# A change to a kernel

A Trainium2 kernel in raw Bass. Each change is traced through the code before it is run; then its result is given, and at the end why.

## The inputs

From the reference program:

~~~python
D_MODEL = 1024
BATCH = 1
SEQ = 2048
DEPTH = 2
DEC_BATCH = 8
DEC_SEQ = 4
PAST_LEN = 4096
PAGE_SIZE = 128
HEAD_DIM = 128
H_A = 4
H_B = 4
H_C = 4
H_D = 4
W_A = H_A * HEAD_DIM
W_B = H_B * HEAD_DIM
W_C = H_C * HEAD_DIM
W_D = H_D * HEAD_DIM
CONV_W = 4
CHUNK = 64
Q_BLOCK = 128
D_BRANCHES = ((128, 1), (512, 4), (2048, 16))
D_WIN_MAX = 2048
RET_DECAY_EXP0 = 5.0
ALIBI_MAX_BIAS = 8.0
FORGET_BIAS_INIT = 3.0
EPS = 1e-6
N_EVEN = (DEPTH + 1) // 2
N_ODD = DEPTH // 2
EVEN_SPLITS = (W_A, W_A, W_A, W_A, H_A, H_A, W_B, W_B, W_B, W_B)
ODD_SPLITS = (W_C, W_C, W_C, W_C, H_C, W_D, W_D, W_D, W_D)
EVEN_IN = 4 * W_A + 2 * H_A + 4 * W_B
ODD_IN = 4 * W_C + H_C + 4 * W_D
kernel_name = 'hybrid_deltanet_retention_fox_dilated_step'
F32 = jnp.float32
~~~

The reference program's inputs, by name, type and shape:

~~~text
x_prompt: float32 [1, 2048, 1024]
x_sample: float32 [8, 4, 1024]
cache_fox_k: float32 [320, 1, 128, 4, 128]
cache_fox_v: float32 [320, 1, 128, 4, 128]
cache_fox_logf: float32 [320, 1, 128, 4]
page_table: int32 [8, 32]
cache_win_k: float32 [1, 8, 2048, 4, 128]
cache_win_v: float32 [1, 8, 2048, 4, 128]
state_delta: float32 [1, 8, 4, 128, 128]
state_delta_conv: float32 [1, 8, 3, 1536]
state_ret: float32 [1, 8, 4, 128, 128]
norm_even: float32 [1, 1024]
w_in_even: float32 [1, 1024, 4104]
conv_w: float32 [1, 4, 1536]
a_log: float32 [1, 4]
dt_bias: float32 [1, 4]
a_norm: float32 [1, 128]
b_norm: float32 [1, 512]
w_out_even: float32 [1, 1024, 1024]
norm_odd: float32 [1, 1024]
w_in_odd: float32 [1, 1024, 4100]
c_q_norm: float32 [1, 128]
c_k_norm: float32 [1, 128]
f_bias: float32 [1, 4]
d_q_norm: float32 [1, 128]
d_k_norm: float32 [1, 128]
w_out_odd: float32 [1, 1024, 1024]
~~~

## The kernel

This version passes the check below. Parts that the changes do not touch are left out, as marked.

~~~python
from contextlib import ExitStack
import numpy as np
import concourse.bass as bass
from concourse import mybir
from concourse.alu_op_type import AluOpType as ALU
F32 = mybir.dt.float32
I32 = mybir.dt.int32
ACT = mybir.ActivationFunctionType
X = mybir.AxisListType.X
P = 128
D_MODEL = 1024
KT = D_MODEL // P
# ... lines 13 to 21 left out
HD = H * P
G = 4
PAGE = 128
NPG = 32
NPHYS = 320
WBUF = 2048
WT = 7
# ... lines 29 to 36 left out
def shape_constants():
# ... lines 38 to 61 left out
    c["page_reset"] = np.broadcast_to((np.arange(H * NPG) % NPG != 0)[None, :], (P, H * NPG))
# ... lines 63 to 89 left out
    for h in range(H):
# ... lines 91 to 95 left out
        ds = s[None, :] - s[:, None]
        ret[h, :TS, 258:290] = np.where(same & (ds >= 0), np.exp(np.maximum(ds, 0) * lg[h]) * SCALE, 0)
# ... lines 98 to 108 left out
def repeat(ap, axis, n):
    ap = ap.unsqueeze(axis)
    shape = list(ap.shape)
    shape[axis] = n
    return ap.broadcast_to(shape)
def clear(nc, sems):
    with nc.Block() as block:
        @block.gpsimd
        def _(pool):
            for s in sems:
                pool.sem_clear(s)
class Chip:
    pass
def load_tokens(nc, k, io):
    with ExitStack() as c:
        sem = lambda n: c.enter_context(nc.semaphore(n))
        const_loaded, vec_loaded = sem("const_loaded"), sem("vec_loaded")
        x_loaded = [sem("x_loaded0"), sem("x_loaded1")]
        rows_loaded, rows_turned, rows_copied = sem("rows_loaded"), sem("rows_turned"), sem("rows_copied")
        x_turned, left_copied, right_copied = sem("x_turned"), sem("left_copied"), sem("right_copied")
# ... lines 129 to 131 left out
        vectors = [(k.g_even, io.norm_even[0].rearrange("(k p) -> p k", p=P)),
# ... lines 133 to 139 left out
                   (k.pages, io.page_table.rearrange("b n -> (b n)").unsqueeze(0))]
# ... lines 141 to 188 left out
    clear(nc, [const_loaded, vec_loaded, *x_loaded, rows_loaded, rows_turned, rows_copied, x_turned, left_copied, right_copied])
def token_norms(nc, k, layer):
    with ExitStack() as c:
        sem = lambda n: c.enter_context(nc.semaphore(f"{n}_{layer}"))
        squared, summed, logged, rooted = sem("squared"), sem("summed"), sem("logged"), sem("rooted")
# ... lines 194 to 215 left out
    clear(nc, [squared, summed, logged, rooted])
def row_gates_even(nc, k, io):
    with ExitStack() as c:
        sem = lambda n: c.enter_context(nc.semaphore(n))
        w_loaded, w_zero, w_scaled = sem("gw_loaded"), sem("gw_zero"), sem("gw_scaled")
        row_ready, row_taken = sem("row_ready"), sem("row_taken")
        a_step, d_step = sem("gate_act"), sem("gate_dve")
        turned, cols_ready, stored = sem("gates_turned"), sem("gate_cols"), sem("g_stored")
# ... lines 224 to 296 left out
    clear(nc, [w_loaded, w_zero, w_scaled, row_ready, row_taken, a_step, d_step, turned, cols_ready, stored])
def head_weights(k, io, branch, h, w_loaded, w_scaled):
# ... lines 299 to 302 left out
    def sync(sp):
        for m in range(4):
            sp.dma_start(k.w[:, :, m * P:(m + 1) * P], wv[:, :, bass.ds(h * P + offs[m], P)]).then_inc(w_loaded, 16)
# ... lines 306 to 310 left out
def first_weights(nc, k, io, branch):
    with nc.semaphore(f"w_loaded_{branch}0") as w_loaded, nc.semaphore(f"w_scaled_{branch}0") as w_scaled:
# ... lines 313 to 320 left out
        clear(nc, [w_loaded, w_scaled])
def project_head(nc, k, io, c, branch, h, dst):
    sem = lambda n: c.enter_context(nc.semaphore(f"{n}_{branch}"))
    w_loaded, w_scaled, proj_ready, proj_taken = sem("w_loaded"), sem("w_scaled"), sem("proj_ready"), sem("proj_taken")
# ... lines 325 to 352 left out
class Order:
    def __init__(self, eng, sem):
        self.eng, self.sem, self.n = eng, sem, 0
    def after(self, ins):
        ins.then_inc(self.sem, 1)
        self.n += 1
        self.eng.wait_ge(self.sem, self.n)
def head_A(nc, k, io, h):
    with ExitStack() as c:
        sbuf = lambda n, s: c.enter_context(nc.sbuf_tensor(n, s, F32))[:]
        sem = lambda n: c.enter_context(nc.semaphore(n))
# ... lines 364 to 391 left out
        s = {n: sem(n) for n in names}
# ... lines 393 to 397 left out
        def _(sp):
            sp.dma_start(g_row, io.scr_g[bass.ds(h, 1), :].broadcast_to([P, NT])).then_inc(s["g_loaded"], 16)
            sp.wait_ge(s["conv_out"], 1)
            for m in range(3):
                col = bass.ds(h * P + m * HD, P)
# ... lines 403 to 406 left out
            sp.dma_start(S0, io.state_delta[0, :, bass.ds(h, 1), :, :].rearrange("b o k v -> k (b o) v")).then_inc(s["s_loaded"], 16)
            sp.wait_ge(s["s_kept"], TILES)
            sp.dma_start(io.out_delta_prompt[0, 0, bass.ds(h, 1)].rearrange("o k v -> (o k) v"), S[:, TILES % 2, :]).then_inc(s["out_stored"], 16)
            sp.wait_ge(s["sn_kept"], 1)
            sp.dma_start(io.out_delta_sample[0, :, bass.ds(h, 1), :, :].rearrange("b o k v -> k (b o) v"), S0).then_inc(s["out_stored"], 16)
# ... lines 412 to 414 left out
            sp.dma_start(io.scr_o[bass.ds(h, 1)].rearrange("o p n -> (o p) n"), O).then_inc(s["out_stored"], 16)
# ... lines 416 to 547 left out
        def _(dve):
            d = Order(dve, s["dve_order"])
            for m in range(3):
                dve.memset(raw[:, m, 0:3], 0.0)
                last = dve.tensor_copy(raw[:, m, 3 + T:].rearrange("p (b r) -> p b r", r=7)[:, :, 0:3],
                                       k.conv_cols[:, bass.ds(h + m * H, 1), 0:24].rearrange("p o (b r) -> p (o b) r", r=3))
            d.after(last)
            cw = k.cw_head
            for m in range(3):
                last = dve.tensor_copy(cw[:, m, :], k.conv_cols[:, bass.ds(h + m * H, 1), 24:28].rearrange("p o r -> p (o r)"))
            d.after(last)
            d.after(dve.tensor_copy(hcol[:, 0:2, :], k.gate_cols[:, :, bass.ds(h, 1), :].rearrange("p u o t -> p u (o t)")))
# ... lines 560 to 722 left out
        def _(act):
            a = Order(act, s["act_order"])
            for b in (h, h + H):
                for dst, src in ((io.out_win_k_sample, io.cache_win_k), (io.out_win_v_sample, io.cache_win_v)):
                    act.dma_start(dst[0, bass.ds(b, 1), 0:WBUF - L].rearrange("b (g r) h d -> (b g) (r h d)", g=28),
                                  src[0, bass.ds(b, 1), L:WBUF].rearrange("b (g r) h d -> (b g) (r h d)", g=28)).then_inc(k.windows_shifted, 16)
# ... lines 729 to 767 left out
    clear(nc, w_sems + list(s.values()))
def head_B(nc, k, io, h):
    with ExitStack() as c:
        sbuf = lambda n, s: c.enter_context(nc.sbuf_tensor(n, s, F32))[:]
        sem = lambda n: c.enter_context(nc.semaphore(n))
# ... lines 773 to 786 left out
        s = {n: sem(n) for n in names}
# ... lines 788 to 790 left out
        def _(sp):
            sp.dma_start(ret, io.c_ret[bass.ds(h, 1)].rearrange("o p n -> (o p) n")).then_inc(s["ret_loaded"], 16)
            sp.dma_start(R0, io.state_ret[0, :, bass.ds(h, 1), :, :].rearrange("b o k v -> k (b o) v")).then_inc(s["r0_loaded"], 16)
# ... lines 794 to 796 left out
            sp.dma_start(io.out_ret_prompt[0, 0, bass.ds(h, 1)].rearrange("o k v -> (o k) v"), R[:, TILES % 2, :]).then_inc(s["stored_b"], 16)
            sp.wait_ge(s["rn_kept"], 1)
            sp.dma_start(io.out_ret_sample[0, :, bass.ds(h, 1), :, :].rearrange("b o k v -> k (b o) v"), R0).then_inc(s["stored_b"], 16)
            sp.wait_ge(s["post_b"], 1)
            sp.dma_start(io.scr_o[bass.ds(h + H, 1)].rearrange("o p n -> (o p) n"), O).then_inc(s["stored_b"], 16)
# ... lines 802 to 856 left out
        def _(dve):
            d = Order(dve, s["order_b"])
            dve.memset(R[:, 0, :], 0.0)
            dve.tensor_copy(bn, k.b_norm[:, bass.ds(h, 1)])
# ... lines 861 to 924 left out
    clear(nc, w_sems + list(s.values()))
def output_projection(nc, k, io, layer):
    with ExitStack() as c:
        sem = lambda n: c.enter_context(nc.semaphore(f"{n}_{layer}"))
        wout = c.enter_context(nc.sbuf_tensor(f"wout{layer}", [P, KT, D_MODEL], F32))[:]
        o = k.big[:, 0:2 * KT * CH].rearrange("p (s k n) -> p s k n", s=2, k=KT)
        wo_loaded, o_loaded = sem("wo_loaded"), [sem("o_loaded0"), sem("o_loaded1")]
        y_made, y_added = sem("y_made"), sem("y_added")
# ... lines 933 to 962 left out
    clear(nc, [wo_loaded, *o_loaded, y_made, y_added])
def row_gates_odd(nc, k, io):
    with ExitStack() as c:
        sem = lambda n: c.enter_context(nc.semaphore(n))
        w_loaded, w_scaled = sem("fw_loaded"), sem("fw_scaled")
        row_ready, row_taken = sem("f_row_ready"), sem("f_row_taken")
        a_step, d_step = sem("f_act"), sem("f_dve")
        turned, cols_ready, stored = sem("f_turned"), sem("f_cols"), sem("f_stored")
# ... lines 971 to 1027 left out
    clear(nc, [w_loaded, w_scaled, row_ready, row_taken, a_step, d_step, turned, cols_ready, stored])
def head_attention(nc, k, io, h, branch):
    with ExitStack() as c:
        sbuf = lambda n, s: c.enter_context(nc.sbuf_tensor(f"{n}{branch}", s, F32))[:]
        sem = lambda n: c.enter_context(nc.semaphore(f"{n}_{branch}"))
# ... lines 1033 to 1052 left out
        s = {n: sem(n) for n in names}
# ... lines 1054 to 1064 left out
        def _(sp):
            src = io.scr_f[bass.ds(h, 1), :].broadcast_to([P, T]) if fox else io.c_window[bass.ds(h, 1)].rearrange("o p n -> (o p) n")
# ... lines 1067 to 1071 left out
            for dst, ap in ((kout, ktok), (vout, vtok)):
                sp.dma_start(dst[:, bass.ds(h, 1), :].rearrange("(t p) o d -> p t (o d)", p=P), ap[:, 0:TILES, :]).then_inc(s["stored"], 16)
            if fox:
                for dst, ap in ((ks, ktok), (vs, vtok)):
                    sp.dma_start(dst[:, bass.ds(h, 1), :].rearrange("t o d -> t (o d)"), ap[0:TS, TILES, :]).then_inc(s["stored"], 16)
            else:
                for dst, ap in ((io.out_win_k_sample, ktok), (io.out_win_v_sample, vtok)):
                    for b in range(B):
                        sp.dma_start(dst[0, b, WBUF - L:WBUF, bass.ds(h, 1), :].rearrange("l o d -> l (o d)"), ap[b * L:(b + 1) * L, TILES, :]).then_inc(s["stored"], 16)
            sp.wait_ge(s["o_done"], TILES)
            sp.dma_start(io.scr_o[bass.ds(h + (0 if fox else H), 1)].rearrange("o p n -> (o p) n")[:, 0:T], O[:, 0:T]).then_inc(s["stored"], 16)
# ... lines 1083 to 1160 left out
        def _(dve):
# ... lines 1162 to 1179 left out
            for which, src in ((0, Q[:, 0, T:NT]), (1, Q[:, 1, T:NT]), (2, Q[:, 3, T:NT])):
                dve.tensor_copy(keep[:, which, bass.ds(h, 1), :].rearrange("p o t -> p (o t)"), src)
            dve.tensor_copy((k.foxv if fox else k.winv)[:, bass.ds(h, 1), :].rearrange("t o d -> t (o d)"), vtok[0:TS, TILES, :])
# ... lines 1183 to 1210 left out
                        dve.wait_ge(s["recip_ready"], i)
                        dve.wait_ge(s["o_made"], i)
                        dve.tensor_scalar(otok[:, (i - 1) % 2, :], k.ps[6 + (i - 1) % 2][:, 0:P], stat[:, (i - 1) % 3, 2:3], None,
                                          ALU.mult).then_inc(s["otok_ready"], 1)
                    if step == 2 and i:
                        dve.wait_ge(s["o_turned"], i)
                        dve.tensor_tensor(O[:, (i - 1) * P:i * P], k.ps[6 + (i - 1) % 2][:, P:2 * P], Q[:, 3, (i - 1) * P:i * P],
                                          ALU.mult).then_inc(s["o_done"], 1)
                if i + 2 < TILES:
                    maximum(i + 2)
        @block.scalar
        def _(act):
            act.wait_ge(w_sems[3], NC)
            act.activation(Q[:, 3, :], Q[:, 3, :], ACT.Silu).then_inc(s["gate_done"], 1)
            for m in range(2):
                act.wait_ge(w_sems[3], (m + 2) * NC)
                act.activation(squares[m], Q[:, m, :], ACT.Square).then_inc(s["sq_done"], 1)
                act.wait_ge(s["ss_done"], m + 1)
                for n in range(NC):
                    act.activation(squares[m][:, n * CH:(n + 1) * CH], k.ps[SUMS + n][:, 0:CH], ACT.Ln, bias=k.eps, scale=1.0 / P).then_inc(s["ln_done"], 1)
                act.wait_ge(s["ln_done"], (m + 1) * NC)
                act.activation(squares[m], squares[m], ACT.Exp, scale=-0.5).then_inc(s["root_done"], 1)
            def soft(i):
                n = (i + 1) * P
                act.wait_ge(s["max_ready"], i + 1)
                act.activation(slots[i % 3][:, 0:n], slots[i % 3][:, 0:n], ACT.Exp, bias=stat[:, i % 3, 0:1],
                               accum_out=stat[:, i % 3, 1:2]).then_inc(s["exp_done"], 1)
            soft(0)
            for i in range(TILES):
                if i + 1 < TILES:
                    soft(i + 1)
                for ch in range(2, n_chunks[i]):
                    at = first[i] + ch
                    n = in_chunk(i, ch) * P
                    act.wait_ge(s["wt_made"], at + 1)
                    act.copy(wt[:, at % 2, 0:n], k.ps[4 + at % 2][:, 0:n]).then_inc(s["wt_kept_s"], 1)
    clear(nc, w_sems + list(s.values()))
def sample_new_scores(nc, k, io):
    with ExitStack() as c:
        sem = lambda n: c.enter_context(nc.semaphore(n))
        prefix, dot, negated, centred = sem("new_prefix"), sem("new_dot"), sem("new_negated"), sem("new_centred")
        col = c.enter_context(nc.sbuf_tensor("newcol", [TS, H], F32))[:]
        block = c.enter_context(nc.Block())
        @block.tensor
        def _(pe):
            pe.matmul(k.ps[0][0:TS, 0:H], k.c("s_prefix")[0:TS, :], k.logf_cols[0:TS, TILES, :], start=True, stop=True).then_inc(prefix, 1)
            for f, keep in enumerate((k.foxs, k.wins)):
                for hh in range(H):
                    last = pe.matmul(k.ps[1 + f][0:TS, hh * TS:(hh + 1) * TS], keep[:, 1, hh, :], keep[:, 0, hh, :], start=True, stop=True)
                last.then_inc(dot, 1)
        @block.vector
        def _(dve):
            dve.memset(k.sc_all[:, :, :], -BIG)
            dve.memset(k.qpad[:, :, :, :], 0.0)
            dve.wait_ge(prefix, 1)
            dve.tensor_scalar(col, k.ps[0][0:TS, 0:H], -1.0, None, ALU.mult).then_inc(negated, 1)
            dve.wait_ge(dot, 2)
            dve.wait_ge(negated, 1)
            dve.tensor_tensor(k.snew[:, 0], k.ps[1][0:TS, 0:P].rearrange("p (h t) -> p h t", h=H), repeat(col, 2, TS), ALU.add).then_inc(centred, 1)
            dve.wait_ge(centred, 1)
            dve.tensor_tensor(k.snew[:, 0], k.snew[:, 0], repeat(k.c("s_bias")[0:TS, :], 1, H), ALU.add)
            dve.tensor_tensor(k.snew[:, 1], k.ps[2][0:TS, 0:P].rearrange("p (h t) -> p h t", h=H),
                              k.c("s_window")[0:TS, :].rearrange("p (h t) -> p h t", h=H), ALU.add)
    clear(nc, [prefix, dot, negated, centred])
def sample_attention(nc, k, io, b):
    with ExitStack() as c:
        sbuf = lambda n, s: c.enter_context(nc.sbuf_tensor(n, s, F32))[:]
        sem = lambda n: c.enter_context(nc.semaphore(n))
        RING = 4
        ITEMS = NPG + WT
        GR = 4 * H
        GROUPS = -(-ITEMS // G)
        FOX_GROUPS = NPG // G
        kring, kt = sbuf("kring", [P, RING, HD]), sbuf("kt", [P, 2, H, G * P])
        srow = sbuf("srow", [GR, 2, G * P])
        vwin = sbuf("vwin", [P, WT, HD])
        vslot = [k.big[:, i * HD:(i + 1) * HD] for i in range(28)] + [k.rstd[:, i * HD:(i + 1) * HD] for i in range(4)]
        pr = sbuf("pr", [P, NPG + 1 + WT + 1, GR])
        lfp = sbuf("lfp", [NPG, PAGE * H])
        lft, pre, later, fbias = [sbuf(n, [P, H * NPG]) for n in ("lft", "pre", "later", "fbias")]
# ... lines 1291 to 1297 stand in the diff
        s = {n: sem(n) for n in names}
        block = c.enter_context(nc.Block())
        sc = k.sc_all
        kf, vf = io.cache_fox_k.rearrange("n o t h d -> n t (o h d)"), io.cache_fox_v.rearrange("n o t h d -> n t (o h d)")
        lf = io.cache_fox_logf.rearrange("n o t h -> n (o t h)")
        kw, vw = (a[0].rearrange("b r h d -> b r (h d)") for a in (io.cache_win_k, io.cache_win_v))
        by_act = lambda p: p % 2 == 1 or p >= 36
        kept_by = lambda p: ("kt_kept_s" if by_act(p) else "kt_kept_v", sum(by_act(x) == by_act(p) for x in range(p + 1)))
        in_group = lambda g: min(G, ITEMS - G * g)
        parts = (slice(0, NPG + 1), slice(NPG + 1, NPG + 2 + WT))
        scores_at = (k.ps[4], k.ps[5][:, 0:WT * GR])
        small = (k.ps[6], k.ps[7])
        def window_tile(src, i):
# ... lines 1311 to 1338 stand in the diff
                pe.wait_ge(k_loaded[p % RING], 16 * (p // RING + 1))
                if p >= 2:
                    name, count = kept_by(p - 2)
                    pe.wait_ge(s[name], count)
                for hh in range(H):
                    last = pe.transpose(k.ps[p % 2][:, hh * P:(hh + 1) * P], kring[:, p % RING, hh * P:(hh + 1) * P], k.c("ident"))
                last.then_inc(s["k_turned"], 1)
            def score(g):
                for p in range(G * g, G * g + in_group(g)):
                    name, count = kept_by(p)
                    pe.wait_ge(s[name], count)
                if g == 0:
                    pe.wait_ge(s["q_ready"], 1)
                if g >= 2:
                    pe.wait_ge(s["rows_kept"], g - 1)
                n = in_group(g) * P
                for hh in range(H):
                    last = pe.matmul(k.ps[2 + g % 2][0:GR, 0:n], k.qpad[:, int(g >= FOX_GROUPS), hh, :], kt[:, g % 2, hh, 0:n],
                                     start=(hh == 0), stop=(hh == H - 1))
                last.then_inc(s["rows_made"], 1)
            def turn_scores(g):
                pe.wait_ge(s["rows_kept"], g + 1)
                f = int(g >= FOX_GROUPS)
                for i in range(in_group(g)):
                    at = GR * (G * g + i - NPG * f)
                    last = pe.transpose(scores_at[f][:, at:at + GR], srow[:, g % 2, i * P:(i + 1) * P], k.c("ident")[0:GR, 0:GR])
                last.then_inc(s["scores_turned"], 1)
            def turn_maxima(f):
                pe.wait_ge(s["max_cols"], f + 1)
                pe.transpose(small[f][0:GR, 0:P], mx[:, f, :], k.c("ident")).then_inc(s["max_turned"], 1)
            def spread_maxima(f):
                pe.wait_ge(s["max_diag"], f + 1)
                pe.matmul(small[f][:, P:P + GR], k.c("ones")[0:GR, :], mdiag[:, f, :], start=True, stop=True).then_inc(s["max_made"], 1)
            def output(f):
                pe.wait_ge(s["sums_ready"], f + 1)
                pe.matmul(k.ps[2 + f][:, 0:GR], k.c("ones"), sm[:, f, :], start=True, stop=True).then_inc(s["sums_made"], 1)
                pe.wait_ge(s["ov_ready"], f + 1)
                for hh in range(H):
                    last = pe.matmul(k.ps[4 + f][:, 0:GR], ov[:, f, hh * P:(hh + 1) * P], k.c("ident")[0:GR, 0:GR],
                                     start=(hh == 0), stop=(hh == H - 1))
                last.then_inc(s["ot_made"], 1)
            for p in range(ITEMS):
                turn_keys(p)
                if p % G == 1 and p > G:
                    score(p // G - 1)
                if p % G == 3 and p > G:
                    turn_scores(p // G - 1)
                if p == NPG + 2:
                    pe.wait_ge(s["lf_loaded"], 16 * NPG)
                    for hh in range(H):
                        last = pe.transpose(k.ps[6][:, hh * NPG:(hh + 1) * NPG], lfp.rearrange("p (t h) -> p h t", h=H)[:, hh, :], k.c("ident")[0:NPG, 0:NPG])
                    last.then_inc(s["lf_turned"], 1)
                if p == NPG + 4:
                    pe.wait_ge(s["later_ready"], 1)
                    pe.matmul(k.ps[7][:, 0:P], k.c("later"), lft, start=True, stop=False)
                    pe.matmul(k.ps[7][:, 0:P], k.c("ones"), later, start=False, stop=True).then_inc(s["fbias_made"], 1)
            score(GROUPS - 1)
            turn_scores(GROUPS - 2)
            turn_maxima(0)
# ... lines 1398 to 1405 stand in the diff
                if p == 12:
                    spread_maxima(1)
            pe.matmul(k.ps[0][0:GR, :], pr[0:TS, NPG, :], k.foxv.rearrange("t h d -> t (h d)"), start=False, stop=True).then_inc(s["pv_made"], 1)
            pe.wait_ge(s["exp_done"], 2)
            pe.wait_ge(s["vw_loaded"], 16 * WT)
            for i in range(WT):
                pe.matmul(k.ps[1][0:GR, :], pr[:, NPG + 1 + i, :], vwin[:, i, :], start=(i == 0), stop=False)
            pe.matmul(k.ps[1][0:GR, :], pr[0:TS, NPG + 1 + WT, :], k.winv.rearrange("t h d -> t (h d)"), start=False, stop=True).then_inc(s["pv_made"], 1)
            output(0)
            output(1)
        def take_keys(eng, copy, p, kept):
            g = p // G
            eng.wait_ge(s["k_turned"], p + 1)
            if g >= 2 and p % G < 2:
                eng.wait_ge(s["rows_made"], g - 1)
            copy(kt[:, g % 2, :, (p % G) * P:(p % G + 1) * P], k.ps[p % 2].rearrange("p (h t) -> p h t", h=H)).then_inc(s[kept], 1)
        @block.vector
        def _(dve):
            d = Order(dve, s["order"])
            for f, keep in enumerate((k.foxs, k.wins)):
                for hh in range(H):
                    last = dve.tensor_copy(k.qpad[:, f, hh, L * hh:L * hh + L], keep[:, 0, hh, bass.ds(b * L, L)])
            last.then_inc(s["q_ready"], 1)
            for f, blk in ((0, NPG), (1, NPG + 1 + WT)):
                dve.tensor_copy(sc[0:TS, blk, :].rearrange("p (h q) -> p h q", h=H), k.snew[:, f, :, bass.ds(b * L, L)])
            for p in range(ITEMS):
                if not by_act(p):
                    take_keys(dve, dve.tensor_copy, p, "kt_kept_v")
            dve.wait_ge(s["lf_turned"], 1)
            d.after(dve.tensor_copy(lft, k.ps[6][:, 0:P]))
            d.after(dve.tensor_tensor_scan(pre, k.c("page_reset"), lft, 0.0, ALU.mult, ALU.add))
            p3 = pre.rearrange("p (h n) -> p h n", h=H)
            dve.tensor_tensor(later.rearrange("p (h n) -> p h n", h=H), repeat(p3[:, :, NPG - 1], 2, NPG), p3, ALU.subtract).then_inc(s["later_ready"], 1)
            dve.wait_ge(s["fbias_made"], 1)
            d.after(dve.tensor_copy(fbias, k.ps[7][:, 0:P]))
            def maxima(f):
                dve.tensor_reduce(mx[:, f, :], sc[:, parts[f], :].rearrange("p n g -> p g n"), X, ALU.max).then_inc(s["max_cols"], 1)
            def shift(f):
                dve.wait_ge(s["max_turned"], f + 1)
                d.after(dve.tensor_reduce(mrow[:, f:f + 1], small[f][0:GR, 0:P], X, ALU.max))
                dve.tensor_scalar(mdiag[:, f, :], k.c("ident")[0:GR, 0:GR], mrow[:, f:f + 1], None, ALU.mult).then_inc(s["max_diag"], 1)
                dve.wait_ge(s["max_made"], f + 1)
                n = parts[f].stop - parts[f].start
                dve.tensor_tensor(pr[:, parts[f], :], sc[:, parts[f], :], repeat(small[f][:, P:P + GR], 1, n), ALU.subtract).then_inc(s["shifted"], 1)
            def sums(f):
                dve.wait_ge(s["exp_done"], f + 1)
                dve.tensor_reduce(sm[:, f, :], pr[:, parts[f], :].rearrange("p n g -> p g n"), X, ALU.add).then_inc(s["sums_ready"], 1)
            dve.wait_ge(s["scores_turned"], FOX_GROUPS)
            d.after(dve.tensor_tensor(sc[:, 0:NPG, :].rearrange("p n (h q) -> p n h q", h=H), scores_at[0].rearrange("p (n h q) -> p n h q", n=NPG, h=H),
                                      repeat(fbias.rearrange("p (h n) -> p n h", h=H), 3, L), ALU.add))
            maxima(0)
            shift(0)
            dve.wait_ge(s["scores_turned"], GROUPS)
            d.after(dve.tensor_tensor(sc[:, NPG + 1:NPG + 1 + WT, :], scores_at[1].rearrange("p (n g) -> p n g", n=WT),
                                      k.c("window_past").rearrange("p (n g) -> p n g", n=WT), ALU.add))
            maxima(1)
            shift(1)
            sums(0)
            sums(1)
            for f in range(2):
                dve.wait_ge(s["pv_made"], f + 1)
                dve.tensor_tensor(ov[:, f, :], k.ps[f][0:GR, :], k.c("head_cols")[0:GR, :], ALU.mult).then_inc(s["ov_ready"], 1)
            for f, keep in enumerate((k.foxs, k.wins)):
                dve.wait_ge(s["sums_made"], f + 1)
                d.after(dve.reciprocal(rs[:, f, :], k.ps[2 + f][:, 0:GR]))
                dve.wait_ge(s["ot_made"], f + 1)
                d.after(dve.tensor_tensor(res[:, f, :], k.ps[4 + f][:, 0:GR], rs[:, f, :], ALU.mult))
                dve.tensor_tensor(k.osample[:, f * H:(f + 1) * H, bass.ds(b * L, L)], res[:, f, :].rearrange("p (h q) -> p h q", h=H),
                                  keep[:, 2, :, bass.ds(b * L, L)], ALU.mult)
        @block.scalar
        def _(act):
            def take_scores(g):
                act.wait_ge(s["rows_made"], g + 1)
                if g >= 2:
# ... lines 1480 to 1495 stand in the diff
            @block.sync
            def _(sp):
                sp.dma_start(io.scr_o[:, :, T:NT].rearrange("k p n -> p k n"), k.osample).then_inc(stored, 16)
                sp.wait_ge(stored, 16)
        clear(nc, [stored])
def write_tokens(nc, k, io):
    with ExitStack() as c:
        sem = lambda n: c.enter_context(nc.semaphore(n))
        turned, left, right, stored = sem("y_turned"), sem("y_left"), sem("y_right"), [sem("y_stored0"), sem("y_stored1")]
        row = c.enter_context(nc.sbuf_tensor("yrow", [P, 2, D_MODEL], F32))
        block = c.enter_context(nc.Block())
        @block.tensor
        def _(pe):
            for t in range(TILES + 1):
                n = P if t < TILES else TS
                for half, taken in ((0, left), (1, right)):
                    if t >= 2:
                        pe.wait_ge(taken, t - 1)
                    for j in range(4):
                        last = pe.transpose(k.ps[half + 2 * (t % 2)][0:n, j * P:(j + 1) * P], k.xT[:, 4 * half + j, t * P:t * P + n], k.c("ident"))
                    last.then_inc(turned, 1)
        @block.vector
        def _(dve):
            for t in range(TILES + 1):
                n = P if t < TILES else TS
                dve.wait_ge(turned, 2 * t + 1)
                if t >= 2:
                    dve.wait_ge(stored[t % 2], 16 * (t // 2))
                dve.tensor_copy(row[0:n, t % 2, 0:512], k.ps[2 * (t % 2)][0:n, :]).then_inc(left, 1)
        @block.scalar
        def _(act):
            for t in range(TILES + 1):
                n = P if t < TILES else TS
                act.wait_ge(turned, 2 * t + 2)
                if t >= 2:
                    act.wait_ge(stored[t % 2], 16 * (t // 2))
                act.copy(row[0:n, t % 2, 512:1024], k.ps[1 + 2 * (t % 2)][0:n, :]).then_inc(right, 1)
        @block.sync
        def _(sp):
            for t in range(TILES + 1):
                n = P if t < TILES else TS
                sp.wait_ge(left, t + 1)
                sp.wait_ge(right, t + 1)
                dst = io.out_y_prompt[0, t * P:t * P + n, :] if t < TILES else io.out_y_sample.rearrange("b l d -> (b l) d")
                sp.dma_start(dst, row[0:n, t % 2, :]).then_inc(stored[t % 2], 16)
            sp.wait_ge(stored[0], 16 * 9)
            sp.wait_ge(stored[1], 16 * 8)
def build(nc, io, const_names, stop=99):
    with ExitStack() as c:
        sb = lambda n, s, dt=F32: c.enter_context(nc.sbuf_tensor(n, s, dt))[:]
        k = Chip()
        width = io.c_pack.shape[1]
        k.xT, k.rstd = sb("xT", [P, KT, NT]), sb("rstd", [P, NT])
        k.pack = sb("pack", [P, width])
        k.c = lambda n: k.pack[:, const_names[n][0]:const_names[n][0] + const_names[n][1]]
        k.big = sb("big", [P, 4 * NT + KT * 4 * P + NT])
        k.qkvz = k.big[:, 0:4 * NT].rearrange("p (m n) -> p m n", m=4)
        k.w = k.big[:, 4 * NT:4 * NT + KT * 4 * P].rearrange("p (k n) -> p k n", k=KT)
        k.qd = k.big[:, 4 * NT + KT * 4 * P:]
        k.conv_cols, k.cw_head = sb("conv_cols", [P, 12, 28]), sb("cw_head", [P, 3, 4])
        k.gate_cols, k.logf_cols = sb("gate_cols", [P, 2, H, TILES + 1]), sb("logf_cols", [P, TILES + 1, H])
        k.g_even, k.g_odd, k.b_norm = sb("g_even", [P, KT]), sb("g_odd", [P, KT]), sb("b_norm", [P, H])
        k.vec, k.small, k.pages = sb("vec", [P, 5]), sb("small", [36, 4]), sb("pages", [1, B * NPG], I32)
        k.eps, k.one, k.zero = sb("eps", [P, 1]), sb("one", [P, 1]), sb("zero", [P, 324])
        k.ps4 = c.enter_context(nc.psum_tensor("ps0123", [P, 4 * 512], F32))[:]
        k.ps = [k.ps4[:, i * 512:(i + 1) * 512] for i in range(4)]
        k.ps += [c.enter_context(nc.psum_tensor(f"ps{i}", [P, 512], F32))[:] for i in range(4, 8)]
        with nc.semaphore("windows_shifted") as windows_shifted:
            k.windows_shifted = windows_shifted
            with nc.Block() as block:
                @block.vector
                def _(dve):
                    dve.memset(k.eps, EPS)
                    dve.memset(k.one, 1.0)
                    dve.memset(k.zero, 0.0)
                    dve.memset(k.small, 0.0)
            with nc.allow_non_contiguous_dma(reason="a few thousand single words, once"):
                load_tokens(nc, k, io)
            token_norms(nc, k, 0)
            row_gates_even(nc, k, io)
# ... lines 1576 to 1598 left out
            if stop > 6:
                k.qpad = sb("qpad", [P, 2, H, 4 * H])
                k.sc_all = sb("sc_all", [P, NPG + 1 + WT + 1, 4 * H])
# ... lines 1602 to 1699 left out
~~~

## The check

Each version is built for the chip and then run in the instruction-level simulator with its race detector on. The run must end, and the outputs must be finite and agree with the reference within bounds. A version can fail by a data race, a semaphore race, a deadlock, NaN or inf, wrong values, a read of memory that it has not written, or a refusal by the build. The simulator fills memory that was never written with NaN and refuses most reads of bytes that still belong to an earlier tile.

## Change 1, to the kernel above

~~~diff
--- before.py
+++ after.py
@@ -1291,7 +1291,9 @@
         mx, sm, mrow, mdiag, rs = sbuf("mx", [P, 2, GR]), sbuf("sm", [P, 2, GR]), sbuf("mrow", [GR, 2]), sbuf("mdiag", [GR, 2, GR]), sbuf("rs", [P, 2, GR])
         ov, res = srow, sbuf("res", [P, 2, GR])
         k_loaded = [sem(f"k_loaded{i}") for i in range(RING)]
-        names = ["v_loaded", "vw_loaded", "lf_loaded", "k_turned", "kt_kept_v", "kt_kept_s", "rows_made", "rows_kept",
+        VG = 8
+        v_loaded = [sem(f"v_loaded{i}") for i in range(NPG // VG)]
+        names = ["vw_loaded", "lf_loaded", "k_turned", "kt_kept_v", "kt_kept_s", "rows_made", "rows_kept",
                  "scores_turned", "q_ready", "lf_turned", "later_ready", "fbias_made", "max_cols", "max_turned",
                  "max_diag", "max_made", "shifted", "exp_done", "sums_ready", "sums_made", "pv_made", "ov_ready", "ot_made",
                  "order"]
@@ -1311,28 +1313,19 @@
             if i < 3:
                 return src[bass.ds(b, 1), 512 * i:512 * (i + 1), :].rearrange("o (g r) c -> (o g) r c", r=16)[:, 0:4, :]
             return src[bass.ds(b, 1), 1536 + P * (i - 3):1536 + P * (i - 2), :].rearrange("o r c -> (o r) c")
+        def page_of(eng, p):
+            return eng.value_load(k.pages[0:1, bass.ds(b * NPG + p, 1)], min_val=0, max_val=NPHYS - 1)
         @block.sync
         def _(sp):
-            def page_of(p):
-                return sp.value_load(k.pages[0:1, bass.ds(b * NPG + p, 1)], min_val=0, max_val=NPHYS - 1)
-            def values(p):
-                if p < NPG:
-                    sp.dma_start(vslot[p], vf[bass.ds(page_of(p), 1)].rearrange("o t c -> (o t) c")).then_inc(s["v_loaded"], 16)
-                else:
-                    sp.dma_start(vwin[:, p - NPG, :], window_tile(vw, p - NPG)).then_inc(s["vw_loaded"], 16)
             for p in range(ITEMS):
                 if p >= RING:
                     sp.wait_ge(s["k_turned"], p - RING + 1)
                 if p < NPG:
-                    page = page_of(p)
+                    page = page_of(sp, p)
                     sp.dma_start(kring[:, p % RING, :], kf[bass.ds(page, 1)].rearrange("o t c -> (o t) c")).then_inc(k_loaded[p % RING], 16)
                     sp.dma_start(lfp[p:p + 1, :], lf[bass.ds(page, 1), :]).then_inc(s["lf_loaded"], 16)
                 else:
                     sp.dma_start(kring[:, p % RING, :], window_tile(kw, p - NPG)).then_inc(k_loaded[p % RING], 16)
-                if p >= RING:
-                    values(p - RING)
-            for p in range(ITEMS - RING, ITEMS):
-                values(p)
         @block.tensor
         def _(pe):
             def turn_keys(p):
@@ -1398,8 +1391,9 @@
             turn_scores(GROUPS - 1)
             spread_maxima(0)
             pe.wait_ge(s["exp_done"], 1)
-            pe.wait_ge(s["v_loaded"], 16 * NPG)
             for p in range(NPG):
+                if p % VG == 0:
+                    pe.wait_ge(v_loaded[p // VG], 16 * VG)
                 pe.matmul(k.ps[0][0:GR, :], pr[:, p, :], vslot[p], start=(p == 0), stop=False)
                 if p == 6:
                     turn_maxima(1)
@@ -1480,16 +1474,25 @@
                     act.wait_ge(s["scores_turned"], g - 1)
                 n = in_group(g) * P
                 act.copy(srow[:, g % 2, 0:n], k.ps[2 + g % 2][0:GR, 0:n]).then_inc(s["rows_kept"], 1)
+            def values(p):
+                if p < NPG:
+                    act.dma_start(vslot[p], vf[bass.ds(page_of(act, p), 1)].rearrange("o t c -> (o t) c")).then_inc(v_loaded[p // VG], 16)
+                else:
+                    act.dma_start(vwin[:, p - NPG, :], window_tile(vw, p - NPG)).then_inc(s["vw_loaded"], 16)
             for p in range(ITEMS):
                 if by_act(p):
                     take_keys(act, act.copy, p, "kt_kept_s")
+                if p >= RING:
+                    values(p - RING)
                 if p % G == 1 and p > G:
                     take_scores(p // G - 1)
+            for p in range(ITEMS - RING, ITEMS):
+                values(p)
             take_scores(GROUPS - 1)
             for f in range(2):
                 act.wait_ge(s["shifted"], f + 1)
                 act.activation(pr[:, parts[f], :], pr[:, parts[f], :], ACT.Exp).then_inc(s["exp_done"], 1)
-    clear(nc, k_loaded + list(s.values()))
+    clear(nc, k_loaded + v_loaded + list(s.values()))
 def store_sample_heads(nc, k, io):
     with nc.semaphore("sample_stored") as stored:
         with nc.Block() as block:
~~~

### Trace

1. Hunks in order.
 - Names: `"v_loaded"` leaves `names`; `VG = 8` and four semaphores `v_loaded0..3` arrive.
 - Sync: `page_of` takes an engine and moves out of the sync body. `values` leaves SP, and `page_of(sp, p)` serves the key loads.
 - Tensor: one wait `v_loaded >= 512` becomes four waits of `16 * VG` inside the loop on `k.ps[0]`.
 - Scalar: `values` is defined on ACT and issues the 32 `vslot` loads and 7 `vwin` loads. They stand between `take_keys` and `take_scores`, with four after the loop.
 - Clear: `v_loaded` joins the list.

2. Semaphore arithmetic. `p // VG` for p = 0..7 is 0, for 8..15 is 1, and for 24..31 is 3, so each `v_loaded[i]` gets 8 DMAs x 16 = 128. PE waits for 128 at p = 0, 8, 16 and 24. Could a partial set of DMAs satisfy it? The Trainium skill's DMA page warns that two DMAs in flight on one semaphore can fill each other's count, so only the full total is safe. Here 128 is the total ever added in the block, so reaching it means all eight transfers have landed. `vw_loaded` is the same case: 7 x 16 = 112, awaited as `16 * WT` = 112.

3. Coverage of reads. At p = 7 the matmul reads `vslot[7]`, group 0, awaited at p = 0. At p = 8 the wait on group 1 comes before the read. At p = 31 group 3 has been awaited since p = 24. The in-loop calls at p = 6 and p = 12 stay between matmuls and do not touch these semaphores. No read goes ahead of its group's wait.

4. Are all 39 value loads issued exactly once? The ACT loop runs p = 0..38. From p = 4 it issues `values(0)`, and at p = 38 `values(34)`; the tail covers 35..38. Loads 0..31 go to `vslot`, and 32..38 to `vwin[:, 0..6, :]`. The bytes written match those of the removed SP code.

5. Removed waits. The old SP value loads followed `sp.wait_ge(s["k_turned"], p - RING + 1)`, so the first came after `k_turned >= 1`. What now stands before the first ACT load, at p = 4? `by_act(1)` and `by_act(3)` are true, and `take_keys` waits for `k_turned >= 2`, then `>= 4`. PE therefore has already run this block's transposes, which follow in PE program order anything PE did before. The new order is at least as strong as the old at that point. At p = 36..38 `by_act` is also true, so those trips wait for 37, 38 and 39.

6. Overwrite hazard inside the block. `vslot` lies in `k.big` and `k.rstd`: 28 slots x 512 = 14336 words of `k.big`, four slots in `k.rstd`. The printed lines of this block read them only in the PE output matmuls, after the waits. `vwin` is its own tensor. The DVE and ACT work uses `kt`, `srow`, `pr`, `sc`, `lft` and the small tiles, none of which is `k.big`, `k.rstd` or `vwin`. From one sample to the next, PE's last `vwin` matmul precedes the new block's transposes on PE, and step 5 puts the ACT loads behind those.

7. Deadlock question: can ACT's new position stall keys or scores? `act.dma_start` carries no wait of its own, and its offset comes from `value_load` of `k.pages`, which does not depend on this block. ACT trip p = 9 runs: `take_keys(9)` needs `k_turned >= 10`; `values(5)`; `take_scores(1)` needs `rows_made >= 2`. PE makes score group 1 at its own p = 9, after `turn_keys(9)`, needing keys 4..7 kept. ACT keeps 5 and 7 on earlier trips, and DVE keeps 4 and 6. So the pair advances.
 At the end, trip 37 calls `take_scores(8)`, which needs `rows_made >= 9`; PE scores group 8 at p = 37, with keys 32..35 kept. ACT then takes key 38, issues the tail and waits for `rows_made >= 10` from `score(GROUPS - 1)`, whose keys 36..38 are kept by ACT already. Nothing ACT awaits depends on `v_loaded`: exponentials wait for `shifted`, which comes from DVE and PE before the value matmuls for f = 0. For f = 1, `turn_maxima(1)` and `spread_maxima(1)` sit after value waits in groups 0 and 1, whose loads ACT issued long before. The chain closes.

8. SP after the removal: the loop is key and log-forget loads only. `k_loaded[p % RING]` and the ring wait `k_turned >= p - 3` remain. `lf_loaded` is still 32 x 16, awaited as `16 * NPG`. The log-forget wait on PE at p = 34 needs only SP's loads through page 31.

9. Legality on ACT. The Trainium skill's DMA page puts plain copies issued from SP or ACT both on the hardware path. These are plain fp32 loads of 128 rows by 512 words, and `head_A` already issues `act.dma_start` with `bass.ds` slices. `value_load` on ACT is new in the printed code; SP formerly made 64 such loads, and ACT makes 32 with the same index form. `k.pages` is written in `load_tokens`, long before. How registers are assigned is not printed; nothing shown makes 32 on ACT worse than 64 on SP.

10. Semaphore supply: 24 remaining names, 4 `k_loaded` and 4 `v_loaded` make 32, plus `windows_shifted`; the chip has 256. Is the clear ordered? Each `v_loaded` is fully awaited by PE before `output(0)` and the block's end, so no increment is outstanding when Pool clears it. Leaving them out of the clear would have hurt the next sample, but the list contains them.

11. Weighing: no place led to a failure. The riskiest access is ACT's DMA into `vslot` with no explicit wait; `take_keys(3)` with `k_turned >= 4` orders it after earlier work, and `pe.wait_ge(v_loaded[p // VG], 16 * VG)` orders its read. The remaining doubt is the build's treatment of `value_load` on ACT. The forecast is a pass.

Verdict before the run: it passes the check (chance of passing: 88 in 100).

### Result

The version passed the check.

## Why change 1 passed

A near version deadlocked:

~~~text
DeadlockException: Deadlock detected!
simulate(): machine quiescent with 13 timeline(s) still parked — deadlock:
  Core 0: ACT waits for PE, PE waits for ACT.
  The program has branches, so an instruction said to be still to come may never run.
  Core 0: ACT is stuck at I-8619 (EventSemaphore, just before kernel.py:1415): k_turned (Sem161) is 8 and must be >= 10. PE I-7907 (Matmult, kernel.py:1337) adds 1 on each pass of its loop, and PE is stuck in that loop at I-7959; 38 more instructions would add to it.
[cut]
~~~

From that version to this one:

~~~diff
--- before.py
+++ after.py
@@ -1485,8 +1485,8 @@
                 if p >= RING:
                     values(p - RING)
+                if p % G == 1 and p > G:
+                    take_scores(p // G - 1)
             for p in range(ITEMS - RING, ITEMS):
                 values(p)
-                if p % G == 1 and p > G:
-                    take_scores(p // G - 1)
             take_scores(GROUPS - 1)
             for f in range(2):
~~~

The easiest place to break was the order of work on ACT, now that `values` sits in its loop beside `take_keys` and `take_scores`. PE and ACT hand score groups back and forth. `turn_scores(g)` on PE has `pe.wait_ge(s["rows_kept"], g + 1)`, and only ACT's `take_scores(g)` adds to `rows_kept`. PE reaches `turn_scores(0)` at p = 7, after `turn_keys(7)`, with `k_turned` at 8. ACT therefore has to run `take_scores(0)` before `take_keys(9)`, which waits for `k_turned` of 10. The passing version does so: `if p % G == 1 and p > G:` stands inside the main loop and fires at p = 5.

The near version puts those two lines in the tail loop over 35..38, where only p = 37 qualifies. `take_scores(0)` is never issued. The message shows the result: ACT parked with `k_turned` at 8 and needing 10, and PE waiting for ACT. The message does not print PE's own wait; by the counts it is likely `rows_kept >= 1` in `turn_scores(0)`.

The data side holds because each `v_loaded` receives 8 x 16 = 128, which is exactly what `16 * VG` awaits. The DMA skill page's rule is that only the full total shows that the data landed.

The trace in hindsight. The forecast was right. Step 7 decided it: it ran ACT's trips 9, 37 and the tail, and placed `take_scores` between the key trips. It argued from `rows_made` and never quoted `rows_kept` in `turn_scores`, the wait that likely parks PE in the near version, where nothing increments `rows_kept`, nor the `scores_turned` wait inside `take_scores`; these are gaps. Steps 2 to 4 and 10 recount correctly: 128, 112, 39 loads, and 24 + 4 + 4 = 32 semaphores.

One sentence of step 7 is false as written: "Nothing ACT awaits depends on `v_loaded`". ACT's wait for `shifted` of 2 depends on `spread_maxima(1)`, which PE reaches at p = 12 after its waits on `v_loaded[0]` and `v_loaded[1]`. The next lines of the step say so, and its conclusion stands because ACT issued those loads earlier. In step 10 the 256 semaphores are per NeuronCore, not per chip, and some of them are reserved.

Step 9 left open how registers for `value_load` on ACT are assigned; the pass settles that the build accepts it. Step 11 called the `vslot` DMA the riskiest access, while the near run shows that the placement of `take_scores` was the tighter point.

To carry over. When DMA issue moves into the loop of an engine that also drains PSUM for another engine, check that each drain call stays in a loop trip early enough for its partner's wait, by running the semaphore counts to the first trip where both engines wait.
